# A change to a kernel

A Trainium2 kernel in raw Bass. Each change is traced through the code before it is run; then its result is given, and at the end why.

## The inputs

From the reference program:

~~~python
D_MODEL = 1024
BATCH = 1
SEQ = 512
DEPTH = 1
GRID_W = 64
N_HEADS = 8
HEAD_DIM = 64
ATTN_WIDTH = N_HEADS * HEAD_DIM
CONV_WIDTH = D_MODEL // 2
CONV_K = 3
WIN_ROWS_MAX = 8
WIN_COLS = 16
Q_COL_BLOCK = 16
KEY_COL_SPAN = 32
D_FF = 4 * D_MODEL
EPS = 1e-6
NEG_INF = -1e30
PROJ_SPLITS = [ATTN_WIDTH, ATTN_WIDTH, ATTN_WIDTH, CONV_WIDTH, CONV_WIDTH, CONV_WIDTH, D_MODEL]
PROJ_WIDTH = 3 * ATTN_WIDTH + 3 * CONV_WIDTH + 2 * D_MODEL
DEPTH_2 = 2
N_A_LAYERS = DEPTH_2 // 2
N_B_LAYERS = DEPTH_2 - N_A_LAYERS
D_FF_2 = 2816
RMS_EPS = 1e-6
RWKV_HEAD = 64
RWKV_HEADS = D_MODEL // RWKV_HEAD
DECAY_LORA = 64
AAA_LORA = 64
GATE_LORA = 128
GN_EPS = 64e-5
ATT_HEAD = 64
Q_HEADS = D_MODEL // ATT_HEAD
KV_HEADS = 4
GROUP = Q_HEADS // KV_HEADS
WINDOW = 128
BLOCK = 128
KV_WIDTH = KV_HEADS * ATT_HEAD
MASK_VALUE = -1e30
_drawn_inputs = setup_inputs
def setup_inputs(seed=0):
    out = dict(first_inputs(seed))
    for name, value in second_inputs(seed + 1).items():
        if name != "x":
            out[name + "_2"] = value
    return out
def setup_inputs(seed=0):
    import zlib
    import numpy as np
    out = dict(_drawn_inputs(seed))
    spreads = {}
    factors = {'q_norm_g': 8.0,
     'k_norm_g': 8.0,
     'rwkv_w1_2': 8.0,
     'rwkv_w2_2': 8.0,
     'rwkv_gn_b_2': 3.492,
     'attn_b_q_2': 8.0}
    for name, (base, spread) in spreads.items():
        noise = np.random.default_rng([zlib.crc32(name.encode()), seed]).standard_normal(out[name].shape)
        drawn = base * np.exp(spread * noise) if base else spread * noise
        out[name] = __import__('jax').numpy.asarray(drawn.astype(out[name].dtype))
    for name, factor in factors.items():
        out[name] = (out[name] * factor).astype(out[name].dtype)
    return out
~~~

## The kernel

This version passes the check below. Parts that the changes do not touch are left out, as marked.

~~~python
from contextlib import ExitStack
import numpy as np
from concourse import mybir
from concourse.alu_op_type import AluOpType as ALU
F32 = mybir.dt.float32
F32R = mybir.dt.float32r
ACT = mybir.ActivationFunctionType
AX_X = mybir.AxisListType.X
P = 128
T = 512
D = 1024
NT = D // P
# ... lines 13 to 31 left out
FIRST = {}
_n = 0
for _name, _k in _PARTS:
    FIRST[_name] = _n
    _n += _k
SLABS = _n
VEC = {}
# ... lines 39 to 43 left out
    VEC[_name] = _v
    _v += _k
NVEC = _v
# ... lines 47 to 92 left out
        rel_c[:, n, :] = np.clip(key[None, :] - q[:, None] + 15, 0, 30)
    return mask, rel_r, rel_c
def swa_masks():
# ... lines 96 to 102 stand in the diff
        def sb(name, shape, dt=F32):
            return ctx.enter_context(nc.sbuf_tensor(name, shape, dt))
        def sem(name):
# ... lines 106 to 110 left out
        ybuf = sb("ybuf", [P, NT, T + 2])
        work = sb("work", [P, 24, T])
        scratch = sb("scratch", [P, 4, T])
        vecs = sb("vecs", [P, NVEC])
# ... lines 115 to 121 left out
        act_hi = nc.alloc_sbuf_tensor_at("act_hi", [P, NT, T], F32R, offset=base)
        act_lo = nc.alloc_sbuf_tensor_at("act_lo", [P, NT, T], F32R, offset=base + 8 * T * 4)
        hid_hi = nc.alloc_sbuf_tensor_at("hid_hi", [P, NT, T], F32R, offset=base + 16 * T * 4)
        hid_lo = nc.alloc_sbuf_tensor_at("hid_lo", [P, NT, T], F32R, offset=base + 24 * T * 4)
        ps = ctx.enter_context(nc.psum_tensor("ps", [P, 8, 512], F32))
        spill = nc.dram_tensor("spill", [8, P, NT, T], F32).ap()
        R_, K_, V_, LW_, A_, G_, Y_, BON_ = range(8)
        S = {n: sem(n) for n in (
# ... lines 130 to 132 left out
            "post_done",
            "gate_made", "hid_made", "tile_made",
            "qk_sq", "qk_sum", "qk_mean", "qk_root", "qk_recip", "qk_bcast", "qk_done",
            "at_s", "at_vblk", "at_vt", "at_max", "at_exp", "at_vtok", "at_p", "at_pt", "at_ptsb", "at_o", "at_osb",
            "branch_made", "merged_made", "conv_done", "out_stored",
# ... lines 138 to 144 stand in the diff
        )}
        raw_loaded = (S["raw0_loaded"], S["raw1_loaded"])
        banks_free = (S["banks0_free"], S["banks1_free"])
# ... lines 148 to 150 left out
        def vec(name, k=0):
            return vecs[:, VEC[name] + k:VEC[name] + k + 1]
        def pairs(t):
# ... lines 154 to 160 stand in the diff
        rows16b_duo = work[0:16, 22, :]
        MIX = (1, 4, 5, 0, 2, 3)
        def u_now(k):
            return ybuf[:, k, 1:T + 1]
# ... lines 165 to 179 left out
        PRE = [n for n in NORMS if not n.endswith("post")]
        PRE_NO = {n: i for i, n in enumerate(PRE)}
        SPLIT_NO = {n: i for i, n in enumerate(n for n in PRE if n != "mixer0_pre")}
        POST_NO = {n: i for i, n in enumerate([n for n in NORMS if n.endswith("post")])}
        GAIN = {"first": "norm1_g", "mlp": "norm2_g", "kv": "kv_norm_g",
                "ffn0_pre": "norm_g0", "ffn0_post": "norm_g1", "mixer0_pre": "norm_g2", "mixer0_post": "norm_g3",
# ... lines 186 to 192 stand in the diff
        for f in range(4):
            for cn, n in enumerate(FFN_CHUNKS):
                PAIR_STEPS[f"ffn{f}_{cn}"] = _h
                _h += n // 2
        STEPS = (16, 32)
# ... lines 198 to 204 left out
        y_sb, bonus_sb = work[:, 22:24, :], scratch[:, 2:4, :]
# ... lines 206 to 253 left out
        def _(sp):
            sp.dma_start(cst[:], cst_in).then_inc(S["consts_loaded"], 16)
            sp.dma_start(vecs[:], vec_in).then_inc(S["consts_loaded"], 16)
            sp.dma_start(x[:], x_in).then_inc(S["x_loaded"], 16)
            for s in range(2):
# ... lines 259 to 265 stand in the diff
        @block.gpsimd
        def _(pool):
            def split(first, end):
                if end <= first:
                    return
                with pool.Fori(first // 2, end // 2) as i:
                    for s in range(2):
# ... lines 273 to 285 stand in the diff
                    for k in range(kt):
                        a = k * 256 + m * 128
                        wh, wl = w_hi[:, s, a:a + 128], w_lo[:, s, a:a + 128]
                        out = ps[:, 2 * s + m, :]
                        mm(out, wh, hi[:, k0 + k, :], start=(k == 0), stop=False)
                        mm(out, wh, lo[:, k0 + k, :], start=False, stop=False)
# ... lines 292 to 298 stand in the diff
                slab_start(first, 0, s)
                for m in range(4):
                    for k in range(4):
# ... lines 302 to 304 left out
                        mm(out, wh, hi[:, k0 + k, :], start=(k == 0), stop=False)
                        mm(out, wh, lo[:, k0 + k, :], start=False, stop=False)
                        inst = mm(out, wl, hi[:, k0 + k, :], start=False, stop=(k == 3))
                inst.then_inc(S["slab_mm"], 1)
            def norm(name):
                r = NORM[name]
                for k in range(NT):
                    pe.wait_ge(S["sq_made"], NT * r + k + 1)
                    for t in range(4):
                        inst = mm(ps[:, 4, t:t + 1], scratch[:, k % 2, 128 * t:128 * t + 128], c("mean", n=1),
                                  start=(k == 0 and t == 0), stop=(k == NT - 1), skip_group_check=True)
                    inst.then_inc(S["sum_mm"], 1)
                pe.wait_ge(S["diag_made"], r + 1)
                mm(ps[:, 5, :], c("ones"), scratch[:, 2, :], start=True, stop=True).then_inc(S["rstd_mm"], 1)
            def pre(name):
                norm(name)
                pe.wait_ge(S["ulo_made"], NT * (SPLIT_NO[name] + 1))
            def hidden(key, first, n, kt):
                slabs(first, n, act_hi, act_lo)
                pe.wait_ge(S["hid_made"], PAIR_STEPS[key] + kt // 2)
                slabs(first + n, 4, hid_hi, hid_lo, kt=kt)
            def ffn(f):
                pre(f"ffn{f}_pre")
                for cn, kt in enumerate(FFN_CHUNKS):
                    hidden(f"ffn{f}_{cn}", FIRST[f"ffn{f}_in{cn}"], kt, kt)
                norm(f"ffn{f}_post")
            def attention(a, q_of, k_of, v_of):
# ... lines 332 to 383 left out
            def rwkv_duo(g):
# ... lines 385 to 407 left out
                for n in range(NCH):
# ... lines 409 to 430 left out
                    if n >= 2:
                        pe.wait_ge(S["y_out"], g * NCH + (n - 1))
# ... lines 433 to 439 left out
                    part(1, at, ch("XT"), lambda a, b, q: rhs_sb[a:b, 64 * q:64 * q + 64], True, True).then_inc(S["sa_mm"], 1)
                    pe.wait_ge(S["sa_out"], g * NCH + (n + 1))
                    waited()
                    part(2, at, ch("bT"), lambda a, b, q: sa_sb[a:b, 64 * q:64 * q + 64], False, True).then_inc(S["st_mm"], 1)
                    part(3 + n % 2, at, lambda a, b, q: sa_sb[a:b, 64 * q:64 * q + 64], ch("RbT"), False, True).then_inc(S["y_mm"], 1)
# ... lines 445 to 448 left out
            for j in range(8):
                pe.wait_ge(S["qk_sq"], j + 1)
                mm(ps[0:16, 4, :], c("sel", 16 * j), scratch[:, j % 2, :], start=(j == 0), stop=(j == 7)).then_inc(S["qk_sum"], 1)
# ... lines 452 to 459 left out
            for s in range(2):
                pe.wait_ge(S["branch_made"], 1)
# ... lines 462 to 464 left out
            slabs(FIRST["gates"], 8, act_hi, act_lo)
            pe.wait_ge(S["merged_made"], 1)
            slabs(FIRST["w_o"], 4, act_hi, act_lo)
# ... lines 468 to 475 stand in the diff
            pe.wait_ge(S["lo_made"], n + 1)
            for j, (col, hi, lo) in enumerate(((0, act_hi, act_lo), (0, hid_hi, hid_lo), (128, act_hi, act_lo))):
                pe.wait_ge(S["mix_lo"], NT * (j + 1))
                for k in range(NT):
                    a = k * 256 + col
                    wh, wl = w_hi[:, 0, a:a + 128], w_lo[:, 0, a:a + 128]
                    mm(ps[:, j, :], wh, hi[:, k, :], start=(k == 0), stop=False)
                    mm(ps[:, j, :], wh, lo[:, k, :], start=False, stop=False)
                    inst = mm(ps[:, j, :], wl, hi[:, k, :], start=False, stop=(k == NT - 1))
                inst.then_inc(S["lora_mm"] if j < 2 else S["slab_mm"], 1)
            pe.wait_ge(S["lora_lo"], 1)
            pe.wait_ge(S["lo_made"], n + 2)
            for j in range(24):
# ... lines 489 to 497 left out
                inst.then_inc(S["lora_mm"] if j < 23 else S["slab_mm"], 1)
# ... lines 499 to 505 left out
            pe.wait_ge(banks_free[0], FIRST["rwkv_o"] // 2)
            pe.wait_ge(banks_free[1], FIRST["rwkv_o"] // 2)
            with pe.Fori(0, 4) as g:
                rwkv_duo(g)
            for m in range(NT):
# ... lines 511 to 514 left out
                if m:
                    pe.wait_ge(S["gn_sq"], m)
                    mm(ps[0:16, 6, :], c("sel", 16 * (m - 1)), scratch[:, (m - 1) % 2, :], start=(m == 1), stop=False).then_inc(S["gn_sum"], 1)
            pe.wait_ge(S["gn_sq"], NT)
            mm(ps[0:16, 6, :], c("sel", 16 * 7), scratch[:, 1, :], start=False, stop=True).then_inc(S["gn_sum"], 1)
# ... lines 520 to 522 left out
                    pe.wait_ge(S["gn_scaled"], m - 1)
                mm(ps[:, 4 + m % 2, :], spread[0:16, 128 * m:128 * m + 128], rows16, start=True, stop=True).then_inc(S["gn_bcast"], 1)
            pe.wait_ge(S["gn_lo"], NT)
# ... lines 526 to 533 stand in the diff
            pre("mixer1_pre")
            slabs(FIRST["q2"], 4, act_hi, act_lo)
            for s in range(2):
                pe.wait_ge(banks_free[s], FIRST["o2"] // 2)
# ... lines 538 to 541 left out
            inst.then_inc(S["vtok_mm"], 1)
            pe.wait_ge(S["vtok_out"], 1)
            attention(1, swa_q, swa_k, swa_v)
            pe.wait_ge(S["branch_made"], 2)
            slabs(FIRST["o2"], 4, act_hi, act_lo)
            norm("mixer1_post")
            ffn(3)
        @block.scalar
        def _(act):
# ... lines 551 to 557 stand in the diff
                    if more:
                        hi_next(first, i, s)
# ... lines 560 to 568 stand in the diff
                    one(count // 2 - 1, 0)
                    one(count // 2 - 1, 1, more=False)
            def evacuated(end):
                for s in range(2):
                    act.wait_ge(banks_free[s], end // 2)
            def norm(name, src):
                r = NORM[name]
                posts = sum(n.endswith("post") for n in NORMS[:r])
                if src is x_of and posts:
                    act.wait_ge(S["post_done"], posts)
                for k in range(NT):
                    if k >= 2 or r:
                        act.wait_ge(S["sum_mm"], NT * r + k - 1 if k >= 2 else NT * r)
                    af(scratch[:, k % 2, :], src(k), ACT.Square).then_inc(S["sq_made"], 1)
                act.wait_ge(S["mean_made"], r + 1)
                af(small[:, 4:8], small[:, 0:4], ACT.Sqrt).then_inc(S["root_made"], 1)
            def pre(name, src):
                norm(name, src)
                for k in range(NT):
                    act.wait_ge(S["u_made"], NT * PRE_NO[name] + k + 1)
                    nc.scalar.copy(act_hi[:, k, :], work[:, k, :]).then_inc(S["uhi_made"], 1)
            def x_of(k):
                return x[:, k, :]
            def y_of(k):
                return ybuf[:, k, 0:T]
            def ffn(f):
                pre(f"ffn{f}_pre", x_of)
                for cn, n in enumerate(FFN_CHUNKS):
                    def gate(i, s):
                        if s == 0:
                            act.wait_ge(S["hid_made"], i + PAIR_STEPS[f"ffn{f}_{cn}"])
                            af(work[:, 8, :], ps[:, 0, :], ACT.Silu)
                            af(work[:, 9, :], ps[:, 1, :], ACT.Silu).then_inc(banks_free[0], 1)
                    first = FIRST[f"ffn{f}_in{cn}"]
                    with act.Fori(0, n // 2) as i:
                        hi_next(first, i, 0)
                        act.wait_ge(S["slab_mm"], i * 2 + (first + 1))
                        gate(i, 0)
                        hi_next(first, i, 1)
                    slabs(first + n, 4)
                evacuated(FIRST[f"ffn{f}_out2"] + 4)
                norm(f"ffn{f}_post", y_of)
            def attention(a, exp_out):
                g0, steps = 16 * a, STEPS[a]
                for t in range(steps + 2):
                    if t < steps:
# ... lines 615 to 622 left out
                        for h in range(2):
                            inst = af(p_buf[:, t % 2, h, :], p_buf[:, t % 2, h, :], ACT.Exp,
                                      bias=small[:, 12 + 2 * (t % 2) + h:13 + 2 * (t % 2) + h],
                                      accum_out=small[:, 16 + 2 * (t % 2) + h:17 + 2 * (t % 2) + h])
                        if a == 1:
                            for h in range(2):
                                inst = af(small[:, 24 + 2 * (t % 2) + h:25 + 2 * (t % 2) + h],
                                          sinks[:, 2 * (t // 4) + h:2 * (t // 4) + h + 1], ACT.Exp,
                                          bias=small[:, 12 + 2 * (t % 2) + h:13 + 2 * (t % 2) + h])
# ... lines 632 to 648 left out
                        nc.scalar.copy(work[:, tile, 128 * j:128 * j + 128], ps[:, 3, 0:128]).then_inc(S["at_osb"], 1)
# ... lines 650 to 663 left out
            def rwkv_act():
# ... lines 665 to 675 left out
                act.wait_ge(S["slab_mm"], n0 + 1)
                af(work[:, 2, :], ps[:, 2, :], ACT.Sigmoid).then_inc(banks_free[0], 1)
                hi_next(n0, 0, 1)
                act.wait_ge(S["lora_lo"], 1)
                for j in range(24):
# ... lines 681 to 683 left out
                    else:
                        act.wait_ge(S["slab_mm"], n0 + 2)
# ... lines 686 to 689 left out
                    inst.then_inc(S["lora_out"] if j < 23 else banks_free[1], 1)
                act.wait_ge(banks_free[1], n0 // 2 + 1)
                for kind, row in enumerate((LW_, A_, G_)):
                    act.dma_start(spill[row], work[:, 8 * kind:8 * kind + 8, :]).then_inc(S["spilled"], 16)
                mix(3, lambda: act.wait_ge(S["slab_mm"], n0 + 1))
                mix(4, lambda: act.wait_ge(S["slab_mm"], n0 + 2))
                act.wait_ge(S["spilled"], 48)
                for j, (name, row) in enumerate((("r", R_), ("k", K_), ("v", V_))):
                    def keep(i, s):
                        nc.scalar.copy(pairs(work)[:, i * 2 + (4 * j + s)], banks(2 * s)).then_inc(banks_free[s], 1)
                    if j == 1:
                        mix(5, lambda: act.wait_ge(S["slab_mm"], FIRST["k"]))
                    slabs(FIRST[name], 4, keep)
                    evacuated(FIRST[name] + 4)
                    act.dma_start(spill[row], work[:, 8 * j:8 * j + 8, :]).then_inc(S["spilled"], 16)
                act.dma_start(spread[0:16, :], spread_in).then_inc(S["spread_loaded"], 16)
                act.dma_start(restart, restart_in).then_inc(S["spread_loaded"], 16)
# ... lines 707 to 713 stand in the diff
                    act.wait_ge(S["gn_d"], m + 1)
                    if m >= 2:
                        act.wait_ge(S["gn_sum"], m - 1)
                    af(scratch[:, m % 2, :], work[:, m, :], ACT.Square).then_inc(S["gn_sq"], 1)
                act.wait_ge(S["gn_var"], 1)
                af(rows16b, rows16, ACT.Sqrt).then_inc(S["gn_root"], 1)
                for m in range(NT + 1):
                    if m < NT:
                        act.wait_ge(S["gn_scaled"], m + 1)
                        af(work[:, m, :], work[:, m, :], ACT.Identity, scale=vec("gn_g", m), bias=vec("gn_b", m)).then_inc(S["gn_affine"], 1)
                    if m:
                        act.wait_ge(S["gn_gated"], m)
                        nc.scalar.copy(act_hi[:, m - 1, :], work[:, m - 1, :]).then_inc(S["gn_hi"], 1)
# ... lines 727 to 729 left out
            def duo_act(g):
                act.wait_ge(S["dve_free"], g + 1)
                for tile, row in ((IN_LW, LW_), (IN_A, A_), (IN_K, K_), (IN_R, R_), (IN_V, V_)):
                    act.dma_start(tile, pairs(spill[row])[:, g]).then_inc(S["duo_loaded"], 16)
                act.wait_ge(S["duo_vec"], g + 1)
                act.wait_ge(S["duo_loaded"], g * 80 + 80)
                for q in range(2):
                    nc.scalar.activation(scratch[:, q, :], IN_K[:, q, :], ACT.Square, scale=duo_vec[:, q:q + 1]).then_inc(S["kk_sq"], 1)
# ... lines 738 to 743 left out
                af(rows16b_duo, rows16, ACT.Sqrt).then_inc(S["kk_root"], 1)
                act.wait_ge(S["dve_prep"], g * 2 + 1)
                for q in range(2):
                    run_sum = TMP["Y"][q].rearrange("p (n t) -> p n t", t=CH)
                    af(grown[q][:, :, 1:65], run_sum, ACT.Exp, scale=-DECAY)
                    inst = af(TMP["X"][q], TMP["Y"][q], ACT.Exp, scale=DECAY)
                inst.then_inc(S["act_prep"], 1)
                for n in range(NCH):
                    act.wait_ge(S["sa_mm"], g * NCH + (n + 1))
                    af(sa_sb, ps[:, 1, 0:128], ACT.Copy, scale=-1.0).then_inc(S["sa_out"], 1)
                    act.wait_ge(S["st_mm"], g * NCH + (n + 1))
                    af(state[:, (n + 1) % 2, 64:128], ps[:, 2, 64:128], ACT.Copy, scale=grown[1][:, n, 64:65]).then_inc(S["st_out1"], 1)
# ... lines 756 to 763 stand in the diff
            act.wait_ge(S["x_loaded"], 16)
            pre("first", x_of)
            def qkv(i, s):
                nc.scalar.copy(pairs(work)[:, i * 2 + s], banks(2 * s)).then_inc(banks_free[s], 1)
            slabs(0, 6, qkv)
            def cb(i, s):
                nc.scalar.copy(pairs(ybuf)[:, i * 2 + s], banks(2 * s)).then_inc(banks_free[s], 1)
            slabs(6, 2, cb)
            def cc(i, s):
                nc.scalar.copy(ybuf[:, 4 + 2 * s:6 + 2 * s, 1:T + 1], banks(2 * s)).then_inc(banks_free[s], 1)
            slabs(8, 2, cc)
            slabs(10, 2)
            for j in range(8):
# ... lines 777 to 780 left out
                af(scratch[:, j % 2, :], work[:, j, :], ACT.Square).then_inc(S["qk_sq"], 1)
            act.wait_ge(S["qk_mean"], 1)
            af(rows16b, rows16, ACT.Sqrt).then_inc(S["qk_root"], 1)
            act.wait_ge(S["conv_done"], 1)
            act.dma_start(spread[0:16, :], spread_in).then_inc(S["spread_loaded"], 16)
            attention(0, None)
            act.wait_ge(S["branch_made"], 1)
            def branch(i, s, dst):
                nc.scalar.copy(dst[:, 4 * s:4 * s + 4], ps[:, 4 * s:4 * s + 4, :]).then_inc(banks_free[s], 1)
# ... lines 790 to 796 stand in the diff
                act.wait_ge(S["tile_made"], k + 1)
                nc.scalar.copy(act_hi[:, k, :], ybuf[:, k, 0:T]).then_inc(S["merged_hi"], 1)
            slabs(FIRST["w_o"], 4)
            evacuated(FIRST["w_o"] + 4)
            pre("mlp", x_of)
            for cn in range(4):
                def relu(i, s):
                    act.wait_ge(S["hid_made"], i * 2 + (PAIR_STEPS[f"mlp{cn}"] + s))
                    af(work[:, 8:10, :], banks(2 * s), ACT.Relu).then_inc(S["gate_made"], 1)
# ... lines 806 to 839 stand in the diff
        def _(dve):
            tt = nc.vector.tensor_tensor
            stt = nc.vector.scalar_tensor_tensor
            ts = nc.vector.tensor_scalar
            copy = nc.vector.tensor_copy
            def norm(name):
                r = NORM[name]
                dve.wait_ge(S["sum_mm"], NT * (r + 1))
                ts(small[:, 0:4], ps[:, 4, 0:4], EPS, None, ALU.add).then_inc(S["mean_made"], 1)
                dve.wait_ge(S["root_made"], r + 1)
                nc.vector.reciprocal(small[:, 8:12], small[:, 4:8])
                dve.drain()
                for t in range(4):
                    inst = ts(scratch[:, 2, 128 * t:128 * t + 128], c("ident"), small[:, 8 + t:9 + t], None, ALU.mult)
                inst.then_inc(S["diag_made"], 1)
                dve.wait_ge(S["rstd_mm"], r + 1)
            def pre(name, src, dst=None, split=True):
                norm(name)
                for k in range(NT):
                    stt(out=work[:, k, :] if dst is None else dst(k), in0=src(k), scalar=vec(GAIN[name], k), in1=ps[:, 5, :],
                        op0=ALU.mult, op1=ALU.mult).then_inc(S["u_made"], 1)
                if split:
                    for k in range(NT):
                        dve.wait_ge(S["uhi_made"], NT * SPLIT_NO[name] + k + 1)
                        tt(act_lo[:, k, :], work[:, k, :], act_hi[:, k, :].bitcast(F32), ALU.subtract).then_inc(S["ulo_made"], 1)
            def post(name, factor):
                norm(name)
                for k in range(NT):
                    stt(out=work[:, k, :], in0=ybuf[:, k, 0:T], scalar=vec(GAIN[name], k), in1=ps[:, 5, :],
                        op0=ALU.mult, op1=ALU.mult)
                dve.drain()
                for k in range(NT):
                    inst = stt(out=x[:, k, :], in0=work[:, k, :], scalar=factor, in1=x[:, k, :], op0=ALU.mult, op1=ALU.add)
                inst.then_inc(S["post_done"], 1)
            def x_of(k):
                return x[:, k, :]
            def slabs(first, count, body):
                with dve.Fori(0, count // 2) as i:
                    for s in range(2):
                        dve.wait_ge(S["slab_mm"], i * 2 + (first + s + 1))
                        body(i, s)
# ... lines 881 to 890 left out
            def ffn(f):
                pre(f"ffn{f}_pre", x_of)
                for cn, n in enumerate(FFN_CHUNKS):
                    first = FIRST[f"ffn{f}_in{cn}"]
                    with dve.Fori(0, n // 2) as i:
                        dve.wait_ge(S["slab_mm"], i * 2 + (first + 2))
                        dve.wait_ge(banks_free[0], i + (first // 2 + 1))
                        hidden_pair(i, 1)
                    first += n
                    if cn == 0:
                        slabs(first, 4, lambda i, s: copy(pairs(ybuf)[:, i * 2 + s], banks(2 * s)).then_inc(banks_free[s], 1))
                    else:
                        slabs(first, 4, add_to(ybuf))
                post(f"ffn{f}_post", 0.5)
            def attention(a, heads_bias):
                g0, steps = 16 * a, STEPS[a]
                for t in range(steps + 1):
                    if t < steps:
                        g, b = g0 + t, t % 2
                        dve.wait_ge(S["at_s"], g + 1)
                        if t >= 2:
                            dve.wait_ge(S["at_pt"], g - 1)
                        tt(p_buf[:, b, :, :], ps[:, 6:8, 0:256], heads_bias(t), ALU.add)
                        dve.drain()
                        nc.vector.tensor_reduce(small[:, 20 + 2 * b:22 + 2 * b], p_buf[:, b, :, :], AX_X, ALU.max)
                        dve.drain()
                        if a == 1:
                            tt(small[:, 20 + 2 * b:22 + 2 * b], small[:, 20 + 2 * b:22 + 2 * b], sinks[:, 2 * (t // 4):2 * (t // 4) + 2], ALU.max)
                            dve.drain()
                        ts(small[:, 12 + 2 * b:14 + 2 * b], small[:, 20 + 2 * b:22 + 2 * b], -1.0, None, ALU.mult).then_inc(S["at_max"], 1)
                    if t >= 1:
                        g, b = g0 + t - 1, (t - 1) % 2
                        dve.wait_ge(S["at_exp"], g + 1)
                        if a == 1:
                            tt(small[:, 16 + 2 * b:18 + 2 * b], small[:, 16 + 2 * b:18 + 2 * b], small[:, 24 + 2 * b:26 + 2 * b], ALU.add)
                            dve.drain()
                        nc.vector.reciprocal(small[:, 28 + 2 * b:30 + 2 * b], small[:, 16 + 2 * b:18 + 2 * b])
                        dve.drain()
                        for h in range(2):
                            inst = ts(p_buf[:, b, h, :], p_buf[:, b, h, :], small[:, 28 + 2 * b + h:29 + 2 * b + h], None, ALU.mult)
                        inst.then_inc(S["at_p"], 1)
            def rwkv_dve():
# ... lines 933 to 941 left out
                for j in range(6):
                    hi, lo = (hid_hi, hid_lo) if j in (1, 4) else (act_hi, act_lo)
# ... lines 944 to 989 left out
                slabs(FIRST["rwkv_o"], 4, lambda i, s: copy(pairs(ybuf)[:, i * 2 + s], banks(2 * s)).then_inc(banks_free[s], 1))
# ... lines 991 to 995 left out
            def duo_dve(g):
# ... lines 997 to 1005 left out
                ts(rows16, ps[0:16, 0, :], 1e-24, None, ALU.max).then_inc(S["kk_max"], 1)
# ... lines 1007 to 1009 left out
                dve.drain()
# ... lines 1011 to 1014 left out
                dve.drain()
# ... lines 1016 to 1019 left out
                for q in range(2):
                    dve.wait_ge(job_mm[q], g * len(JOBS) + 1)
                    tt(TMP["kk"][q], TMP["kk"][q], ps[:, 4 * q, :], ALU.mult).then_inc(job_out[q], 1)
                dve.drain()
                tt(work[:, 14:16, :], work[:, 12:14, :], IN_A, ALU.mult)
                for q in range(2):
# ... lines 1026 to 1032 stand in the diff
                    for q in range(2):
                        dve.wait_ge(job_mm[q], g * len(JOBS) + (j + 1))
                        p = ps[:, 4 * q + j % 4, :]
                        if name == "KabT":
                            tt(chunks(TMP["XT"][q]), chunks(p), mask("firstT"), ALU.mult)
                            inst = tt(chunks(TMP[name][q]), chunks(p), mask(m), ALU.mult)
                        elif name == "X":
                            tt(chunks(TMP["X"][q]), chunks(p), mask(m), ALU.mult)
                            dve.drain()
# ... lines 1042 to 1053 left out
                nc.vector.memset(state[:, 0, 0:64], 0.0).then_inc(S["st_out"], 1)
                nc.vector.memset(state[:, 0, 64:128], 0.0).then_inc(S["st_out1"], 1)
                for n in range(NCH):
                    dve.wait_ge(S["rhs_mm"], g * NCH + (n + 1))
                    copy(rhs_sb, ps[:, 0, 0:128]).then_inc(S["rhs_out"], 1)
                    dve.wait_ge(S["st_mm"], g * NCH + (n + 1))
                    dve.wait_ge(S["st_out1"], g * (NCH + 1) + (n + 2))
# ... lines 1061 to 1066 stand in the diff
            dve.wait_ge(S["bias_loaded"], 32)
            ts(gains8[:, 0:1], vec("q_norm_g"), 0.125, None, ALU.mult)
            na_bias = work[:, 12:24, :].rearrange("p k t -> p (k t)").rearrange("p (h k) -> p h k", h=8)
            na_mask = area[:, 24:26, :].rearrange("p k t -> p (k t)")[:, 0:768]
            pre("first", x_of)
            tt(na_bias, na_bias, na_mask.unsqueeze(1).broadcast_to([P, 8, 768]), ALU.add)
            for s in range(2):
                dve.wait_ge(S["slab_mm"], 11 + s)
                z = ybuf[:, 4 + 2 * s:6 + 2 * s, 1:T + 1]
                tt(z, banks(2 * s), z, ALU.mult).then_inc(banks_free[s], 1)
            dve.drain()
            for j in range(4):
                z = ybuf[:, 4 + j, :]
                ts(area[:, 16 + j, :], z[:, 0:T], vec("conv_w", j), None, ALU.mult)
                dve.drain()
                for n in (1, 2):
                    stt(out=area[:, 16 + j, :], in0=z[:, n:n + T], scalar=vec("conv_w", 4 * n + j), in1=area[:, 16 + j, :],
                        op0=ALU.mult, op1=ALU.add)
                    dve.drain()
            dve.wait_ge(S["slab_mm"], 12)
            tt(area[:, 16:20, :], area[:, 16:20, :], ybuf[:, 0:4, 0:T], ALU.mult)
            dve.drain()
            copy(hid_hi[:, 4:8, :], area[:, 16:20, :])
            dve.drain()
            tt(hid_lo[:, 4:8, :], area[:, 16:20, :], hid_hi[:, 4:8, :].bitcast(F32), ALU.subtract).then_inc(S["conv_done"], 1)
            dve.wait_ge(S["qk_sum"], 8)
            ts(rows16, ps[0:16, 4, :], 1 / 64, EPS, ALU.mult, ALU.add).then_inc(S["qk_mean"], 1)
# ... lines 1094 to 1111 left out
            dve.wait_ge(S["at_osb"], STEPS[0])
# ... lines 1113 to 1115 left out
            dve.drain()
# ... lines 1117 to 1120 left out
            inst.then_inc(S["branch_made"], 1)
            n0 = FIRST["gates"]
            def gated(acc):
                def body(i, s, off):
                    dve.wait_ge(banks_free[s], i + (n0 // 2 + 1 + off))
# ... lines 1126 to 1128 left out
            with dve.Fori(0, 2) as i:
                for s in range(2):
                    gated(ybuf)(i, s, 0).then_inc(S["gate_made2"], 1)
            with dve.Fori(0, 2) as i:
                for s in range(2):
                    gated(work)(i, s, 2).then_inc(S["gate_made2"], 1)
            dve.drain()
            for k in range(NT):
                tt(ybuf[:, k, 0:T], ybuf[:, k, 0:T], work[:, k, :], ALU.add).then_inc(S["tile_made"], 1)
            for k in range(NT):
                dve.wait_ge(S["merged_hi"], k + 1)
                inst = tt(act_lo[:, k, :], ybuf[:, k, 0:T], act_hi[:, k, :].bitcast(F32), ALU.subtract)
            inst.then_inc(S["merged_made"], 1)
            slabs(FIRST["w_o"], 4, add_to(x))
            pre("mlp", x_of)
            for cn in range(4):
                def relu2(i, s):
                    dve.wait_ge(S["gate_made"], i * 2 + (PAIR_STEPS[f"mlp{cn}"] + s + 1))
# ... lines 1147 to 1181 stand in the diff
        kt = w.shape[0] // P
        v = w.reshape(kt, P, w.shape[1] // width, width).transpose(2, 1, 0, 3)
        n = FIRST[name]
# ... lines 1185 to 1191 left out
    for cn in range(4):
# ... lines 1193 to 1197 left out
        for cn, n in enumerate(FFN_CHUNKS):
# ... lines 1199 to 1215 left out
def vectors_of(a):
    rows = {"norm1_g": a["norm1_g"], "norm2_g": a["norm2_g"], "kv_norm_g": a["kv_norm_g_2"], "b_kv": a["b_kv_2"],
            "w0": a["rwkv_w0_2"], "a0": a["rwkv_a0_2"], "k_k": a["rwkv_k_k_2"], "k_a": a["rwkv_k_a_2"],
            "r_k": a["rwkv_r_k_2"], "gn_g": a["rwkv_gn_g_2"], "gn_b": a["rwkv_gn_b_2"], "b_o": a["attn_b_o_2"],
            "b_q": a["attn_b_q_2"].reshape(16, 64)[HEADS], "conv_w": a["conv_w"],
            "q_norm_g": np.concatenate([a["q_norm_g"]] * 2), "k_norm_g": np.concatenate([a["k_norm_g"]] * 2)}
    for i in range(12):
        rows[f"norm_g{i}"] = a["norm_g_2"][i // 6, i % 6]
# ... lines 1224 to 1230 stand in the diff
    mask, rel_r, rel_c = na_tables()
    rpb = a["rpb"][0]
    bias = np.stack([rpb[:, rel_r, rel_c[:, n, :]] for n in range(3)], 2).transpose(1, 0, 2, 3)
    consts = constants()
    consts[:, NCST - 16:] = a["attn_sinks_2"][0][HEADS][None, :]
    arrays = {
        "x_in": np.ascontiguousarray(a["x"][0].T.reshape(NT, P, T).transpose(1, 0, 2)),
        "stream": stream_of(a), "vec_in": vectors_of(a), "cst_in": consts, "spread_in": spread_rows(),
        "restart_in": scan_restart(), "bias_in": np.ascontiguousarray(bias.reshape(P, 12, T)), "mask_in": mask.reshape(P, 768),
        "swa_in": swa_masks(),
    }
# ... lines 1242 to 1248 stand in the diff
~~~

## The check

Each version is built for the chip and then run in the instruction-level simulator with its race detector on. The run must end, and the outputs must be finite and agree with the reference within bounds. A version can fail by a data race, a semaphore race, a deadlock, NaN or inf, wrong values, a read of memory that it has not written, or a refusal by the build. The simulator fills memory that was never written with NaN and refuses most reads of bytes that still belong to an earlier tile. The race detector takes semaphore waits and drains, with what follows from them, as order. Queue order serves between TensorE's matmuls and transposes, except in the row-tile case below; on another engine it does not order a compute instruction's write after an earlier compute instruction's read, whatever the distance. It also counts as data races, when nothing orders them, two engines on one PSUM bank and 32-partition quadrant, reads included; two matmuls from different row tiles of one tiling mode into one bank and quadrant; and two Pool instructions in which different Q7 cores both read or both write the same 16 partitions, the cores being counted from each operand's start partition. A wait on an engine's compute instruction covers its earlier compute instructions. Most reads of SBUF or PSUM bytes last written under another tensor's name are refused, padding included.

## Change 1, to the kernel above

~~~diff
--- before.py
+++ after.py
@@ -96,7 +96,7 @@
     q, s = np.arange(P)[:, None], np.arange(256)[None, :]
     ok = (s - 128 <= q) & (s > q)
     return np.stack([np.where(ok & (s >= 128), 0, MASKED), np.where(ok, 0, MASKED)], 1).astype(np.float32)
-def build(nc, stages, x_in, stream, vec_in, cst_in, spread_in, restart_in, bias_in, mask_in, swa_in,
+def build(nc, x_in, stream, vec_in, cst_in, spread_in, restart_in, bias_in, mask_in, swa_in,
           x_out):
     ctx = ExitStack()
     with ctx:
@@ -138,7 +138,7 @@
             "t_made", "mix_made", "mix_hi", "mix_lo", "lora_mm", "lora_lo", "lora_out", "spilled",
             "duo_loaded", "duo_vec", "kk_sq", "kk_sum", "kk_max", "kk_root", "kk_recip", "act_prep",
             "dve_prep", "job0_mm", "job1_mm", "job0_out", "job1_out",
-            "rhs_mm", "rhs_out", "sa_mm", "sa_out", "st_mm", "st_out", "st_out1", "y_mm", "y_out", "y_stored",
+            "rhs_mm", "rhs_out", "sa_mm", "sa_out", "st_mm", "st_out", "st_out1", "y_mm", "y_out",
             "gn_loaded", "gn_mean", "gn_d", "gn_sq", "gn_sum", "gn_var", "gn_root", "gn_recip", "gn_bcast",
             "gn_scaled", "gn_affine", "gn_gated", "gn_hi", "gn_lo", "swa_loaded", "vtok_mm", "vtok_out",
             "pe_waited", "spread_loaded", "dve_free", "gate_made2", "merged_hi",
@@ -154,7 +154,6 @@
             return t[:, :, 0:T].rearrange("p (a b) t -> p a b t", b=2)
         def banks(a, n=2):
             return ps[:, a:a + n, :]
-        last = FIRST["mlp_out3"] + 4 if stages == 1 else FIRST["kv"] if stages == 2 else SLABS
         yflat = ybuf[:].rearrange("p k t -> p (k t)")
         spread, rows16, restart = yflat[:, 0:1024], yflat[0:16, 1024:1536], yflat[:, 1536:2048]
         rows16b = scratch[0:16, 3, :]
@@ -186,7 +185,7 @@
                 "ffn1_pre": "norm_g4", "ffn1_post": "norm_g5", "ffn2_pre": "norm_g6", "ffn2_post": "norm_g7",
                 "mixer1_pre": "norm_g8", "mixer1_post": "norm_g9", "ffn3_pre": "norm_g10", "ffn3_post": "norm_g11"}
         PAIR_STEPS = {}
-        _h = 0
+        _h = 1
         for cn in range(4):
             PAIR_STEPS[f"mlp{cn}"] = _h
             _h += 4
@@ -259,7 +258,7 @@
                 sp.dma_start(w_raw[:, s, :], stream[s]).then_inc(raw_loaded[s], 16)
             sp.dma_start(work[:, 12:24, :], bias_in).then_inc(S["bias_loaded"], 16)
             sp.dma_start(area[:, 24:26, :].rearrange("p k t -> p (k t)")[:, 0:768], mask_in).then_inc(S["bias_loaded"], 16)
-            with sp.Fori(1, last // 2) as i:
+            with sp.Fori(1, SLABS // 2) as i:
                 for s in range(2):
                     sp.wait_ge(S["lo_made"], i * 2 + (s - 1))
                     sp.dma_start(w_raw[:, s, :], stream[i * 2 + s]).then_inc(raw_loaded[s], 16)
@@ -273,13 +272,14 @@
                         pool.wait_ge(S["hi_made"], i * 2 + (s + 1))
                         nc.gpsimd.tensor_tensor(w_lo[:, s, :], w_raw[:, s, :], w_hi[:, s, :].bitcast(F32),
                                                 ALU.subtract).then_inc(S["lo_made"], 1)
-            split(0, last)
+            split(0, SLABS)
         @block.tensor
         def _(pe):
             mm = nc.tensor.matmul
             def slab_start(first, i, s):
                 pe.wait_ge(S["lo_made"], i * 2 + (first + s + 1))
-                pe.wait_ge(banks_free[s], i + first // 2)
+                if first or not isinstance(i, int):
+                    pe.wait_ge(banks_free[s], i + first // 2)
             def slab(first, i, s, hi, lo, k0=0, kt=8):
                 slab_start(first, i, s)
                 for m in range(2):
@@ -292,7 +292,10 @@
                         inst = mm(out, wl, hi[:, k0 + k, :], start=False, stop=(k == kt - 1))
                 inst.then_inc(S["slab_mm"], 1)
             def slabs(first, count, hi, lo, kt=8):
-                with pe.Fori(0, count // 2) as i:
+                if first == 0:
+                    for s in range(2):
+                        slab(0, 0, s, hi, lo)
+                with pe.Fori(1 if first == 0 else 0, count // 2) as i:
                     for s in range(2):
                         slab(first, i, s, hi, lo, kt=kt)
             def wide_slab(first, s, hi, lo, k0):
@@ -468,8 +471,6 @@
             pre("mlp")
             for cn in range(4):
                 hidden(f"mlp{cn}", FIRST[f"mlp_in{cn}"], 4, 8)
-            if stages == 1:
-                return
             ffn(0)
             norm("mixer0_pre")
             n = FIRST["lora"]
@@ -526,8 +527,6 @@
             slabs(FIRST["rwkv_o"], 4, act_hi, act_lo)
             norm("mixer0_post")
             ffn(1)
-            if stages == 2:
-                return
             pre("kv")
             slabs(FIRST["kv"], 2, act_hi, act_lo)
             ffn(2)
@@ -551,7 +550,8 @@
             af = nc.scalar.activation
             def hi_next(first, i, s):
                 act.wait_ge(raw_loaded[1 - s], (i + (first // 2 + s + 1 if s else first // 2 + 1)) * 16)
-                act.wait_ge(S["slab_mm"], i * 2 + (first + s))
+                if first + s or not isinstance(i, int):
+                    act.wait_ge(S["slab_mm"], i * 2 + (first + s))
                 nc.scalar.copy(w_hi[:, 1 - s, :], w_raw[:, 1 - s, :]).then_inc(S["hi_made"], 1)
             def slabs(first, count, body=None):
                 def one(i, s, more=True):
@@ -560,9 +560,13 @@
                     if body is not None:
                         act.wait_ge(S["slab_mm"], i * 2 + (first + s + 1))
                         body(i, s)
-                end = first + count == last
+                begin = first == 0
+                end = first + count == SLABS
+                if begin:
+                    one(0, 0)
+                    one(0, 1)
                 if count // 2 - end:
-                    with act.Fori(0, count // 2 - end) as i:
+                    with act.Fori(begin, count // 2 - end) as i:
                         one(i, 0)
                         one(i, 1)
                 if end:
@@ -707,7 +711,7 @@
                 act.wait_ge(S["spilled"], 96)
                 with act.Fori(0, 4) as g:
                     duo_act(g)
-                act.wait_ge(S["y_stored"], 32 * 4)
+                act.wait_ge(S["spilled"], 96 + 32 * 4)
                 for n, row in enumerate((Y_, BON_, G_)):
                     act.dma_start(work[:, 8 * n:8 * n + 8, :], spill[row]).then_inc(S["gn_loaded"], 16)
                 for m in range(NT):
@@ -756,8 +760,8 @@
                     act.wait_ge(S["y_mm"], g * NCH + (n + 1))
                     nc.scalar.copy(y_sb[:, :, 64 * n:64 * n + 64], ps[:, 3 + n % 2, 0:128].rearrange("p (q t) -> p q t", q=2)).then_inc(S["y_out"], 1)
                 act.wait_ge(S["y_out"], (g + 1) * NCH)
-                act.dma_start(pairs(spill[Y_])[:, g], y_sb).then_inc(S["y_stored"], 16)
-                act.dma_start(pairs(spill[BON_])[:, g], bonus_sb).then_inc(S["y_stored"], 16)
+                act.dma_start(pairs(spill[Y_])[:, g], y_sb).then_inc(S["spilled"], 16)
+                act.dma_start(pairs(spill[BON_])[:, g], bonus_sb).then_inc(S["spilled"], 16)
             act.wait_ge(S["consts_loaded"], 32)
             act.wait_ge(raw_loaded[0], 16)
             nc.scalar.copy(w_hi[:, 0, :], w_raw[:, 0, :]).then_inc(S["hi_made"], 1)
@@ -790,7 +794,7 @@
             slabs(FIRST["attn_branch"], 2, lambda i, s: branch(i, s, ybuf[:, :, 0:T]))
             slabs(FIRST["conv_branch"], 2, lambda i, s: branch(i, s, work))
             def gates(i, s):
-                act.wait_ge(S["gate_made2"], i * 2 + s)
+                act.wait_ge(S["gate_made2"], i * 2 + (s + 1))
                 af(scratch[:, 0:2, :], banks(2 * s), ACT.Sigmoid).then_inc(banks_free[s], 1)
             slabs(FIRST["gates"], 8, gates)
             for k in range(NT):
@@ -806,34 +810,30 @@
                 slabs(FIRST[f"mlp_in{cn}"], 4, relu)
                 slabs(FIRST[f"mlp_out{cn}"], 4)
             evacuated(FIRST["mlp_out3"] + 4)
-            if stages > 1:
-                ffn(0)
-                rwkv_act()
-                ffn(1)
-                if stages > 2:
-                    pre("kv", x_of)
-                    def kv(i, s):
-                        for m in range(2):
-                            inst = af(work[:, 20 + 2 * s + m, :], ps[:, 2 * s + m, :], ACT.Identity, bias=vec("b_kv", 2 * s + m))
-                        inst.then_inc(banks_free[s], 1)
-                    slabs(FIRST["kv"], 2, kv)
-                    ffn(2)
-                    pre("mixer1_pre", x_of)
-                    act.dma_start(scratch[:, 3, :].rearrange("p (b k) -> p b k", b=2), swa_in).then_inc(S["swa_loaded"], 16)
-                    slabs(FIRST["q2"], 4)
-                    act.wait_ge(S["vtok_mm"], 1)
-                    nc.scalar.copy(work[:, 16:18, :], ps[:, 4:6, :]).then_inc(S["vtok_out"], 1)
-                    attention(1, None)
-                    for k in range(NT):
-                        act.wait_ge(S["at_osb"], STEPS[0] + STEPS[1])
-                        nc.scalar.copy(act_hi[:, k, :], work[:, k, :]).then_inc(S["merged_hi"], 1)
-                    slabs(FIRST["o2"], 4)
-                    evacuated(FIRST["o2"] + 4)
-                    norm("mixer1_post", y_of)
-                    ffn(3)
-                    act.wait_ge(S["post_done"], 6)
-                else:
-                    act.wait_ge(S["post_done"], 3)
+            ffn(0)
+            rwkv_act()
+            ffn(1)
+            pre("kv", x_of)
+            def kv(i, s):
+                for m in range(2):
+                    inst = af(work[:, 20 + 2 * s + m, :], ps[:, 2 * s + m, :], ACT.Identity, bias=vec("b_kv", 2 * s + m))
+                inst.then_inc(banks_free[s], 1)
+            slabs(FIRST["kv"], 2, kv)
+            ffn(2)
+            pre("mixer1_pre", x_of)
+            act.dma_start(scratch[:, 3, :].rearrange("p (b k) -> p b k", b=2), swa_in).then_inc(S["swa_loaded"], 16)
+            slabs(FIRST["q2"], 4)
+            act.wait_ge(S["vtok_mm"], 1)
+            nc.scalar.copy(work[:, 16:18, :], ps[:, 4:6, :]).then_inc(S["vtok_out"], 1)
+            attention(1, None)
+            for k in range(NT):
+                act.wait_ge(S["at_osb"], STEPS[0] + STEPS[1])
+                nc.scalar.copy(act_hi[:, k, :], work[:, k, :]).then_inc(S["merged_hi"], 1)
+            slabs(FIRST["o2"], 4)
+            evacuated(FIRST["o2"] + 4)
+            norm("mixer1_post", y_of)
+            ffn(3)
+            act.wait_ge(S["post_done"], 6)
             act.dma_start(x_out, x[:]).then_inc(S["out_stored"], 16)
             act.wait_ge(S["out_stored"], 16)
         @block.vector
@@ -1026,7 +1026,7 @@
                     tt(chunks(TMP["KK"][q]), chunks(TMP["kk"][q]), grown[q][:, :, 0:64], ALU.mult)
                 dve.drain()
                 tt(work[:, 14:16, :], work[:, 14:16, :], work[:, 10:12, :], ALU.mult).then_inc(S["dve_prep"], 1)
-                dve.wait_ge(S["y_stored"], g * 32)
+                dve.wait_ge(S["spilled"], g * 32 + 96)
                 for j, (name, _, _, m) in enumerate(JOBS):
                     if j == 0:
                         continue
@@ -1061,6 +1061,8 @@
                     ts(state[:, (n + 1) % 2, 0:64], ps[:, 2, 0:64], grown[0][:, n, 64:65], None, ALU.mult).then_inc(S["st_out"], 1)
                 dve.wait_ge(S["y_mm"], (g + 1) * NCH)
                 nc.vector.memset(small[:, 30:31], 0.0).then_inc(S["dve_free"], 1)
+            dve.sem_inc(S["hid_made"], 1)
+            dve.sem_inc(S["gate_made2"], 1)
             for q in range(2):
                 nc.vector.memset(ybuf[:, 4:8, q * (T + 1):q * (T + 1) + 1], 0.0)
             dve.wait_ge(S["consts_loaded"], 32)
@@ -1147,35 +1149,33 @@
                     hidden_pair(i * 2 + s, s)
                 slabs(FIRST[f"mlp_in{cn}"], 4, relu2)
                 slabs(FIRST[f"mlp_out{cn}"], 4, add_to(x))
-            if stages > 1:
-                ffn(0)
-                rwkv_dve()
-                ffn(1)
-                if stages > 2:
-                    pre("kv", x_of)
-                    ffn(2)
-                    pre("mixer1_pre", x_of)
-                    with dve.Fori(0, 2) as i:
-                        for s in range(2):
-                            dve.wait_ge(S["slab_mm"], i * 2 + (FIRST["q2"] + s + 1))
-                            b = vecs[:, VEC["b_q"]:VEC["b_q"] + 8].rearrange("p (a b) -> p a b", b=2)[:, i * 2 + s]
-                            tt(pairs(work)[:, i * 2 + s], banks(2 * s), b.unsqueeze(2).broadcast_to([P, 2, T]), ALU.add)
-                            dve.drain()
-                            ts(pairs(work)[:, i * 2 + s], pairs(work)[:, i * 2 + s], 0.125, None, ALU.mult).then_inc(banks_free[s], 1)
-                    dve.wait_ge(S["swa_loaded"], 16)
-                    swa_mask = scratch[:, 3, :].rearrange("p (b k) -> p b k", b=2)
-                    attention(1, lambda t: swa_mask[:, min(t % 4, 1), :].unsqueeze(1).broadcast_to([P, 2, 256]))
-                    for k in range(NT):
-                        dve.wait_ge(S["merged_hi"], NT + k + 1)
-                        inst = tt(act_lo[:, k, :], work[:, k, :], act_hi[:, k, :].bitcast(F32), ALU.subtract)
-                    inst.then_inc(S["branch_made"], 1)
-                    with dve.Fori(0, 2) as i:
-                        for s in range(2):
-                            dve.wait_ge(S["slab_mm"], i * 2 + (FIRST["o2"] + s + 1))
-                            b = vecs[:, VEC["b_o"]:VEC["b_o"] + 8].rearrange("p (a b) -> p a b", b=2)[:, i * 2 + s]
-                            tt(pairs(ybuf)[:, i * 2 + s], banks(2 * s), b.unsqueeze(2).broadcast_to([P, 2, T]), ALU.add).then_inc(banks_free[s], 1)
-                    post("mixer1_post", 1.0)
-                    ffn(3)
+            ffn(0)
+            rwkv_dve()
+            ffn(1)
+            pre("kv", x_of)
+            ffn(2)
+            pre("mixer1_pre", x_of)
+            with dve.Fori(0, 2) as i:
+                for s in range(2):
+                    dve.wait_ge(S["slab_mm"], i * 2 + (FIRST["q2"] + s + 1))
+                    b = vecs[:, VEC["b_q"]:VEC["b_q"] + 8].rearrange("p (a b) -> p a b", b=2)[:, i * 2 + s]
+                    tt(pairs(work)[:, i * 2 + s], banks(2 * s), b.unsqueeze(2).broadcast_to([P, 2, T]), ALU.add)
+                    dve.drain()
+                    ts(pairs(work)[:, i * 2 + s], pairs(work)[:, i * 2 + s], 0.125, None, ALU.mult).then_inc(banks_free[s], 1)
+            dve.wait_ge(S["swa_loaded"], 16)
+            swa_mask = scratch[:, 3, :].rearrange("p (b k) -> p b k", b=2)
+            attention(1, lambda t: swa_mask[:, min(t % 4, 1), :].unsqueeze(1).broadcast_to([P, 2, 256]))
+            for k in range(NT):
+                dve.wait_ge(S["merged_hi"], NT + k + 1)
+                inst = tt(act_lo[:, k, :], work[:, k, :], act_hi[:, k, :].bitcast(F32), ALU.subtract)
+            inst.then_inc(S["branch_made"], 1)
+            with dve.Fori(0, 2) as i:
+                for s in range(2):
+                    dve.wait_ge(S["slab_mm"], i * 2 + (FIRST["o2"] + s + 1))
+                    b = vecs[:, VEC["b_o"]:VEC["b_o"] + 8].rearrange("p (a b) -> p a b", b=2)[:, i * 2 + s]
+                    tt(pairs(ybuf)[:, i * 2 + s], banks(2 * s), b.unsqueeze(2).broadcast_to([P, 2, T]), ALU.add).then_inc(banks_free[s], 1)
+            post("mixer1_post", 1.0)
+            ffn(3)
 def stream_of(a):
     out = np.zeros((SLABS, P, SLAB), np.float32)
     def put(name, w, width=256, tiles=None):
@@ -1224,7 +1224,7 @@
     for i in range(6):
         rows[f"mu{i}"] = a["rwkv_mu_2"][0, i]
     return np.ascontiguousarray(np.concatenate([np.reshape(rows[n], (-1, P)) for n in VEC]).T)
-def kernel(_stages=3, **inputs):
+def kernel(**inputs):
     import concourse.bacc as bacc
     from concourse.bass_utils import run_bass_kernel_spmd as run
     a = {k: np.asarray(v) for k, v in inputs.items()}
@@ -1242,7 +1242,7 @@
     nc = bacc.Bacc("TRN2", target_bir_lowering=False, num_devices=1)
     aps = {n: nc.dram_tensor(n, v.shape, mybir.dt.from_np(v.dtype), kind="ExternalInput").ap() for n, v in arrays.items()}
     x_out = nc.dram_tensor("x_out", (P, NT, T), F32, kind="ExternalOutput").ap()
-    build(nc, _stages, x_out=x_out, **aps)
+    build(nc, x_out=x_out, **aps)
     r = run(nc, [arrays], core_ids=[0])
     out = r.results[0]["x_out"]
     return np.ascontiguousarray(out.transpose(1, 0, 2).reshape(D, T).T)[None]
~~~

### Trace

1. Hunks in order.
   - `build` loses `stages`; the semaphore list loses `y_stored`; `last` goes.
   - `_h` starts at 1, which moves every `PAIR_STEPS` value used against `hid_made`.
   - `sp.Fori` and `split` end at `SLABS`.
   - `slab_start` skips the `banks_free` wait for first 0 with an int `i`.
   - TensorE `slabs` peels trip 0 when `first == 0`, then starts at 1. Its early returns go.
   - `hi_next` skips the `slab_mm` wait for `first + s` 0 with an int `i`.
   - ScalarE `slabs` peels trip 0 and uses `act.Fori(begin, ...)`.
   - The `y_stored` waits and increments move to `spilled`, offset by 96.
   - The `gates` threshold on `gate_made2` rises by 1.
   - VectorE gets `sem_inc` on `hid_made` and `gate_made2`.
   - Stage conditionals are flattened on ScalarE and VectorE, and `_stages` goes from `kernel`.

2. Stages. The old default was 3, so `last` was `SLABS`, and both `stages > 1` and `stages > 2` held. The flattened bodies match the old nested ones line for line, and the final wait kept is `post_done` 6, the stage-3 one. `sp.Fori(1, SLABS // 2)` and `split(0, SLABS)` have their old bounds. Nothing printed still reads `last`, `stages` or `_stages`.

3. TensorE peel. Does it compute each slab once? With `first == 0`, `slab(0, 0, 0)` and `slab(0, 0, 1)` run, then `Fori(1, count // 2)` takes the rest. The initial call is in left-out lines, so its count is not visible; any even count from 4 gives 2 + 2·(count/2 − 1) slabs, the same total. `kt` is omitted in the peel and is 8, the default. Slab (0,0,0) waits `lo_made` >= 0+0+0+1 = 1; (0,0,1) waits 2. The skipped wait was `banks_free[s] >= 0`, met by any value. Trip 1 has a register `i`, so the second half of the condition holds and it waits `banks_free[s] >= 1`, which is the evacuation of trip 0 on the same banks. `wide_slab` passes int 0 with a nonzero `first`, so its wait stays.

4. ScalarE peel, `slabs(0, 6, qkv)`. `one(0, 0)` calls `hi_next(0, 0, 0)`: it waits `raw_loaded[1] >= 16`, skips the old threshold 0, and writes `w_hi[:, 1]`. Nothing has read that slot yet, so no reader is raced. Then it waits `slab_mm >= 1` and copies banks 0-1 into `pairs(work)[:, 0]`.
   `one(0, 1)`: `hi_next(0, 0, 1)` waits `raw_loaded[0] >= (0+0+1+1)*16 = 32`; `first + s` is 1, so `slab_mm >= 1` is kept, and slot 0 is overwritten only after slab 0's last matmul. Then it waits `slab_mm >= 2` and copies banks 2-3. The loop from 1 to 3 gives i = 1 (`slab_mm` 2, then 3) and i = 2 (4, 5). Six slabs, six `hi_next` calls, as before. Can the wait for raw 32 block? SP's trip 1 at s = 0 needs `lo_made >= 1`, which comes from Pool's split of slab 0, which needs only `hi_made` 1 from the opening copy. It moves.

5. Is the bool start of `Fori` a type fault? `begin` is True only for `first == 0`, elsewhere False. Python bools are ints and compare and add as 1 and 0. `count // 2 - end` is already an int. For the other calls `Fori(False, 2)` means 0 to 2. If the builder insisted on an exact int type it would refuse, but no printed line shows such a check; a small residue stays. At the tail, `end` is true for the slab run ending at `SLABS`, with nonzero `first`, so the last pair is still peeled with int i and nonzero `first`, and its waits remain.

6. `hid_made`. One extra increment comes at VectorE's start. `PAIR_STEPS["mlp0"]` is 1, mlp1 is 5, mlp2 9, mlp3 13, and the FFN entries follow from 17.
   - mlp0: `relu` first waits for 0+1+0 = 1, met by `sem_inc`; the next waits 2, which needs the first `hidden_pair`. TensorE waits 1+4 = 5, that is the extra plus four pairs.
   - mlp3: TensorE waits 17 = 1+16.
   - FFN: `gate` waits `i + PAIR_STEPS`, and TensorE waits `PAIR_STEPS + kt // 2`; both shift by one.
   The body of `hidden_pair` is left out, but it is unchanged and the thresholds all take the same offset. Could the extra increment land after a real one? It is a sequencer operation at the head of the VectorE stream, dispatched before any engine work there, while the first `hidden_pair` waits on `gate_made`, far later. So a count n+1 still means n completed pairs.

7. `gate_made2`. Increments: 1 + 4 + 4 = 9. ScalarE waits i*2+s+1: 1, 2, ..., 8. Trip (0,0) passes on the extra one; trip (0,1) at 2 needs `gated(ybuf)(0,0)`, whose tile is in scratch 0-1 that the next Sigmoid rewrites. Trip (2,0) waits 5, the fourth body. VectorE's body waits for `banks_free`, produced by the Sigmoid of the same step, so the two alternate without a cycle. No other `gate_made2` wait is printed.

8. `spilled`. Can a later DMA's pieces fill an earlier wait? The LW, A and G spills give 48, and ScalarE waits 48 before issuing r, k, v. Those give 96, and ScalarE waits 96 before `duo_act`. So all older transfers are complete before a Y or BON store starts. The page on DMA in the Trainium skill warns that two transfers in flight can fill one count early; here each wait is for the full total of everything issued.
   - g = 0: VectorE waits 96, already seen by ScalarE before it issues the duo loads, hence no block.
   - g = 1: it waits 128, both stores of g = 0. The stores of g = 1 are issued after `y_out >= 2·NCH`, which needs the jobs that VectorE does after this wait, so they cannot contribute.
   - g = 3: it waits 192. The final ScalarE wait is 96+128 = 224, all eight stores.
   The increments all come from ScalarE's queue and the total is exact. The reuse of `scratch[:, 2:4]` and `work[:, 22:24]` after the stores is guarded as before.

9. `dve.sem_inc(S[...], 1)` touches no memory; its legality as a method rests on the builder, and the Trainium skill does not say how it is spelled. An increment of 1 from a compute queue is allowed. The instruction after it is a memset of `ybuf` borders, which depends on neither semaphore.

10. Weighing. No count is left unbalanced and no buffer access is new; only zero-threshold waits were dropped or given a real value. The riskiest change is `spilled` shared by three groups of transfers, closed by `act.wait_ge(S["spilled"], 96)` ahead of the `duo_act` loop and, per group, by the dependence of the stores on `y_out`. The remaining doubts are the bool loop start and `sem_inc` in the builder. The forecast is a pass.

Verdict before the run: it passes the check (chance of passing: 90 in 100).

### Result

The version deadlocked.

~~~text
DeadlockException: Deadlock detected!
simulate(): machine quiescent with 43 timeline(s) still parked — deadlock:
  core 0 I-104: parked on SemWait { wait: SyncWait { sync_type: semaphore, id: 105, ant_name: Some("hi_made"), wait_mode: sem_ge_reg, wait_value: None, wait_reg: Some("Pool_tmp_101") }, receive_overhead_ns: 35 }
  core 0 I-11510: parked on SemWait { wait: SyncWait { sync_type: semaphore, id: 120, ant_name: Some("gate_made"), wait_mode: sem_ge_reg, wait_value: None, wait_reg: Some("DVE_tmp_11507") }, receive_overhead_ns: 7 }
  core 0 I-1188: parked on SemWait { wait: SyncWait { sync_type: semaphore, id: 108, ant_name: Some("banks0_free"), wait_mode: sem_ge_reg, wait_value: None, wait_reg: Some("PE_tmp_1185") }, receive_overhead_ns: 29 }
~~~

## Trying a fix

The message, of which only three of 43 parked entries are shown, has VectorE on `gate_made`, Pool on `hi_made` and TensorE on `banks0_free`. `_h = 1` also shifts `relu2`, which waits `gate_made` at `i * 2 + (PAIR_STEPS[f"mlp{cn}"] + s + 1)`. Its first wait is now 2. `relu(0, 0)` passes on `hid_made` 1 and brings `gate_made` to 1; `relu(0, 1)` waits for `hid_made` 2, which needs the first `hidden_pair`, behind VectorE's wait. That closes the cycle; Pool and TensorE likely starve behind it. `sem_inc` covers `hid_made`, not `gate_made`. A repair must restore thresholds 1 to 16. Dropping `+ 1` in `relu2` does so; an extra `gate_made` increment would let VectorE read before the Relu. No other printed `gate_made` wait exists.

~~~diff
--- before.py
+++ after.py
@@ -1146,5 +1146,5 @@
             for cn in range(4):
                 def relu2(i, s):
-                    dve.wait_ge(S["gate_made"], i * 2 + (PAIR_STEPS[f"mlp{cn}"] + s + 1))
+                    dve.wait_ge(S["gate_made"], i * 2 + (PAIR_STEPS[f"mlp{cn}"] + s))
                     hidden_pair(i * 2 + s, s)
                 slabs(FIRST[f"mlp_in{cn}"], 4, relu2)
~~~

With bases 1, 5, 9 and 13, `relu2` waits for `gate_made` 1 to 16, exactly the sixteen Relu increments. The n-th Relu waits for `hid_made` n, which is the extra increment plus n - 1 finished pairs, so `work[:, 8:10, :]` is still handed over in turn. The patch adds no new access. A left-out use of `PAIR_STEPS`, or a race over `spilled` or `gate_made2` later in the run, could still show; the printed counts make that unlikely. Chance of passing: 92 in 100.

The patched version passed the check.

The pass confirms that the `gate_made` threshold was the fault; the patched version was not run on a chip. The patch cures it and gives up nothing of the change. The try's "an extra `gate_made` increment would let VectorE read before the Relu" is false: with thresholds 2 to 17, that increment plus n Relus makes n + 1, so `dve.sem_inc(S["gate_made"], 1)` was another place to mend. For the same reason "A repair must restore thresholds 1 to 16" is too strict: the thresholds 2 to 17 could stay with that increment added. That `hidden_pair` raises `hid_made` rests on left-out lines.

## Why change 1 failed

The rule is in the code: a wait needs an increment that does not depend on it. Before the change the base was 0, so the n-th `relu2` wait asked for exactly n Relus, and the n-th Relu asked for only n - 1 pairs. The semaphore cycle does not rest on a simulator rule, so a chip would hang too (not run).

The trace in hindsight. Step 6 went wrong. It listed the readers as `relu`, `gate` and TensorE, and concluded "the thresholds all take the same offset". Step 1 had already narrowed `PAIR_STEPS` to values "used against `hid_made`". The fourth printed reader, `relu2`, waits on `gate_made`, and no step evaluated it. The claim that the first real increment is far off because `hidden_pair` waits on `gate_made` touched this very wait without its threshold.

The line stands just above the last VectorE hunk. Counting the last trip would have been enough: mlp3, i = 1, s = 1 asks for 2+13+1+1 = 17, while only 16 Relus increment.

Step 10's "No count is left unbalanced" is false for the same reason. Steps 3, 4, 7 and 8 hold on recount. The doubts about the bool loop start and `sem_inc` were unfounded for this build: the patched version keeps both and passes.

To carry over. When a change shifts a shared base of semaphore thresholds and adds one increment to balance it, list every wait that uses the base, and check for each semaphore named there that it received the same increment or that the wait takes the shift back in its own offset.
